# Layer-0 FFN input in full precision: latent half now written during normalisation from the PSUM scratch banks, with new semaphore waits on two engines

A Trainium2 kernel in raw Bass, reviewed for correctness before it was run.

## The reference

~~~python
import math
import jax, jax.numpy as jnp
from jax import lax
import numpy as np
D_MODEL = 1024
BATCH = 1
SEQ = 512
DEPTH = 2
CTX_LEN = 256
GRID_W = 64
MIX_WIDTH = D_MODEL
GLA_HEADS = 4
GLA_DV = MIX_WIDTH // 2 // GLA_HEADS
GLA_DK = GLA_DV // 2
GLA_RANK = 16
GLA_TAU = 16.0
GLA_CHUNK = 64
GLA_K_W = GLA_HEADS * GLA_DK
GLA_V_W = GLA_HEADS * GLA_DV
FOURIER_GROUPS = 4
FOURIER_WIDTH = MIX_WIDTH // 4
CONV_GROUPS = 4
CONV_WIDTH = MIX_WIDTH - GLA_V_W - FOURIER_WIDTH
CONV_K = 3
FFN_HIDDEN = -(-8 * D_MODEL // (3 * 256)) * 256
RMS_EPS = 1e-6
N_MOD = 6
STATE_COLS = GLA_K_W + GLA_V_W + 2 * GLA_RANK
IN_COLS = STATE_COLS + GLA_K_W + GLA_V_W + FOURIER_WIDTH + 3 * CONV_WIDTH
STATE_SPLITS = [GLA_K_W, GLA_K_W + GLA_V_W, GLA_K_W + GLA_V_W + GLA_RANK]
MAIN_SPLITS = [
    STATE_COLS,
    STATE_COLS + GLA_K_W,
    STATE_COLS + GLA_K_W + GLA_V_W,
    STATE_COLS + GLA_K_W + GLA_V_W + FOURIER_WIDTH,
    STATE_COLS + GLA_K_W + GLA_V_W + FOURIER_WIDTH + CONV_WIDTH,
    STATE_COLS + GLA_K_W + GLA_V_W + FOURIER_WIDTH + 2 * CONV_WIDTH,
]
kernel_name = "hybrid_gla_fourier_conv_dit_block"
def rmsnorm(x, g):
    xf = x.astype(jnp.float32)
    y = xf * lax.rsqrt(jnp.mean(xf * xf, axis=-1, keepdims=True) + RMS_EPS)
    return (y * g.astype(jnp.float32)).astype(x.dtype)
def modulate(h, shift, scale):
    return h * (1 + scale) + shift
def flip(t):
    return jnp.flip(t, axis=1)
def grid_pos_embed(n_tokens, dim, dtype):
    rows = n_tokens // GRID_W
    row = jnp.repeat(jnp.arange(rows, dtype=jnp.float32), GRID_W)
    col = jnp.tile(jnp.arange(GRID_W, dtype=jnp.float32), rows)
    quarter = dim // 4
    freqs = 1.0 / (10000.0 ** (jnp.arange(quarter, dtype=jnp.float32) / quarter))
    def enc(p):
        ang = p[:, None] * freqs[None, :]
        return jnp.concatenate([jnp.sin(ang), jnp.cos(ang)], axis=-1)
    return jnp.concatenate([enc(row), enc(col)], axis=-1).astype(dtype)
def gla_chunked(q, k, v, logg, s0, with_output=True):
    f32 = jnp.float32
    b, l, h, dk = k.shape
    dv = v.shape[-1]
    n = l // GLA_CHUNK
    k = k.astype(f32).reshape(b, n, GLA_CHUNK, h, dk)
    v = v.astype(f32).reshape(b, n, GLA_CHUNK, h, dv)
    g = jnp.cumsum(logg.astype(f32).reshape(b, n, GLA_CHUNK, h, dk), axis=2)
    g_last = g[:, :, -1]
    k_upd = k * jnp.exp(g_last[:, :, None] - g)
    ds = jnp.einsum('bnjhd,bnjhv->nbhdv', k_upd, v)
    decay = jnp.moveaxis(jnp.exp(g_last), 1, 0)
    def step(s, inp):
        dec, d = inp
        return dec[..., None] * s + d, s
    s_final, s_start = lax.scan(step, s0.astype(f32), (decay, ds))
    if not with_output:
        return None, s_final
    q = q.astype(f32).reshape(b, n, GLA_CHUNK, h, dk)
    g_mid = g[:, :, GLA_CHUNK // 2 - 1][:, :, None]
    scores = jnp.einsum('bnihd,bnjhd->bnhij', q * jnp.exp(g - g_mid), k * jnp.exp(g_mid - g))
    mask = jnp.tril(jnp.ones((GLA_CHUNK, GLA_CHUNK), dtype=bool))
    scores = jnp.where(mask, scores, 0.0)
    o_intra = jnp.einsum('bnhij,bnjhv->bnihv', scores, v)
    o_inter = jnp.einsum('bnihd,nbhdv->bnihv', q * jnp.exp(g), s_start)
    return (o_intra + o_inter).reshape(b, l, h, dv), s_final
def gla_state_inputs(p_state, w_dec_f, b_dec_f, w_dec_b, b_dec_b):
    k, v, lr_f, lr_b = jnp.split(p_state, STATE_SPLITS, axis=-1)
    b, l = k.shape[:2]
    k = k.reshape(b, l, GLA_HEADS, GLA_DK)
    v = v.reshape(b, l, GLA_HEADS, GLA_DV)
    logg_f = jax.nn.log_sigmoid((lr_f @ w_dec_f + b_dec_f).astype(jnp.float32)) / GLA_TAU
    logg_b = jax.nn.log_sigmoid((lr_b @ w_dec_b + b_dec_b).astype(jnp.float32)) / GLA_TAU
    return (k, v, logg_f.reshape(b, l, GLA_HEADS, GLA_DK), logg_b.reshape(b, l, GLA_HEADS, GLA_DK))
def zero_state(b):
    return jnp.zeros((b, GLA_HEADS, GLA_DK, GLA_DV), jnp.float32)
def fourier_mix(u):
    b, l, w = u.shape
    uf = u.astype(jnp.float32).reshape(b, l, FOURIER_GROUPS, w // FOURIER_GROUPS)
    y = jnp.fft.fft2(uf, axes=(1, 3), norm="ortho").real
    return y.reshape(b, l, w).astype(u.dtype)
def short_conv(b_gate, c_gate, u, conv_w, conv_b):
    z = c_gate * u
    zp = jnp.pad(z, ((0, 0), (1, 1), (0, 0)))
    y = conv_w[0] * zp[:, :-2] + conv_w[1] * zp[:, 1:-1] + conv_w[2] * zp[:, 2:] + conv_b
    return b_gate * y
def context_states(h, w_in, w_dec_f, b_dec_f, w_dec_b, b_dec_b):
    p_state = h @ w_in[:, :STATE_COLS]
    k, v, gf, gb = gla_state_inputs(p_state, w_dec_f, b_dec_f, w_dec_b, b_dec_b)
    s0 = zero_state(h.shape[0])
    _, s_f = gla_chunked(None, k, v, gf, s0, with_output=False)
    _, s_b = gla_chunked(None, flip(k), flip(v), flip(gb), s0, with_output=False)
    return s_f, s_b
def token_mixer(h, w_in, w_dec_f, b_dec_f, w_dec_b, b_dec_b, gla_norm_w, conv_w, conv_b, w_out, s_f0, s_b0):
    b, l, _ = h.shape
    p = h @ w_in
    p_state, q, r, u_four, b_gate, c_gate, u_conv = jnp.split(p, MAIN_SPLITS, axis=-1)
    k, v, gf, gb = gla_state_inputs(p_state, w_dec_f, b_dec_f, w_dec_b, b_dec_b)
    q = q.reshape(b, l, GLA_HEADS, GLA_DK) * (GLA_DK ** -0.5)
    o_f, s_f = gla_chunked(q, k, v, gf, s_f0)
    o_b, s_b = gla_chunked(flip(q), flip(k), flip(v), flip(gb), s_b0)
    o = o_f + flip(o_b)
    o = o * lax.rsqrt(jnp.mean(o * o, axis=-1, keepdims=True) + RMS_EPS)
    o = o * gla_norm_w.astype(jnp.float32).reshape(GLA_HEADS, GLA_DV)
    y_gla = o.reshape(b, l, GLA_V_W).astype(h.dtype) * jax.nn.silu(r)
    y_four = fourier_mix(u_four)
    y_conv = short_conv(b_gate, c_gate, u_conv, conv_w, conv_b)
    y = jnp.concatenate([y_gla, y_four, y_conv], axis=-1) @ w_out
    return y, s_f, s_b
def ffn_sublayer(x, shift, scale, gate, g_pre, g_post, w_ffn_in, w_ffn_out):
    h = modulate(rmsnorm(x, g_pre), shift, scale)
    a, u = jnp.split(h @ w_ffn_in, 2, axis=-1)
    y = (jax.nn.silu(a) * u) @ w_ffn_out
    return x + gate * rmsnorm(y, g_post)
def setup_inputs(seed: int = 0) -> dict:
    key = jax.random.key(seed)
    ks = jax.random.split(key, 24)
    f32 = jnp.float32
    D = D_MODEL
    def nrm(k, shape, scale):
        return jax.random.normal(k, shape, f32) * scale
    def gain(k, shape):
        return 1.0 + 0.05 * jax.random.normal(k, shape, f32)
    return {
        "x": nrm(ks[0], (BATCH, SEQ, D), 1.0),
        "c": nrm(ks[1], (BATCH, D), 1.0),
        "ctx": nrm(ks[2], (BATCH, CTX_LEN, D), 1.0),
        "c_ctx": nrm(ks[3], (D,), 1.0),
        "w_mod": nrm(ks[4], (DEPTH, D, N_MOD * D), 0.5 * D ** -0.5),
        "b_mod": nrm(ks[5], (DEPTH, N_MOD * D), 0.02),
        "g_mix_pre": gain(ks[6], (DEPTH, D)),
        "g_mix_post": gain(ks[7], (DEPTH, D)),
        "g_ffn_pre": gain(ks[8], (DEPTH, D)),
        "g_ffn_post": gain(ks[9], (DEPTH, D)),
        "w_in": nrm(ks[10], (DEPTH, D, IN_COLS), D ** -0.5),
        "w_dec_f": nrm(ks[11], (DEPTH, GLA_RANK, GLA_K_W), GLA_RANK ** -0.5),
        "b_dec_f": nrm(ks[12], (DEPTH, GLA_K_W), 0.1),
        "w_dec_b": nrm(ks[13], (DEPTH, GLA_RANK, GLA_K_W), GLA_RANK ** -0.5),
        "b_dec_b": nrm(ks[14], (DEPTH, GLA_K_W), 0.1),
        "gla_norm_w": gain(ks[15], (DEPTH, GLA_V_W)),
        "conv_w": nrm(ks[16], (DEPTH, CONV_K, CONV_WIDTH), CONV_K ** -0.5),
        "conv_b": nrm(ks[17], (DEPTH, CONV_WIDTH), 0.02),
        "w_out": nrm(ks[18], (DEPTH, MIX_WIDTH, D), MIX_WIDTH ** -0.5),
        "w_ffn_in": nrm(ks[19], (DEPTH, D, 2 * FFN_HIDDEN), D ** -0.5),
        "w_ffn_out": nrm(ks[20], (DEPTH, FFN_HIDDEN, D), FFN_HIDDEN ** -0.5),
    }
def reference(x, c, ctx, c_ctx, w_mod, b_mod, g_mix_pre, g_mix_post, g_ffn_pre, g_ffn_post,
              w_in, w_dec_f, b_dec_f, w_dec_b, b_dec_b, gla_norm_w, conv_w, conv_b, w_out,
              w_ffn_in, w_ffn_out):
    n_lat = x.shape[1]
    x = x + grid_pos_embed(n_lat, x.shape[-1], x.dtype)[None]
    xc = ctx
    for i in range(DEPTH):
        last = i == DEPTH - 1
        mod_lat = jnp.split((jax.nn.silu(c) @ w_mod[i] + b_mod[i])[:, None, :], N_MOD, axis=-1)
        mod_ctx = jnp.split((jax.nn.silu(c_ctx) @ w_mod[i] + b_mod[i])[None, None, :], N_MOD, axis=-1)
        mix_w = (w_in[i], w_dec_f[i], b_dec_f[i], w_dec_b[i], b_dec_b[i], gla_norm_w[i], conv_w[i], conv_b[i], w_out[i])
        h_lat = modulate(rmsnorm(x, g_mix_pre[i]), mod_lat[0], mod_lat[1])
        h_ctx = modulate(rmsnorm(xc, g_mix_pre[i]), mod_ctx[0], mod_ctx[1])
        if last:
            s_f, s_b = context_states(h_ctx, w_in[i], w_dec_f[i], b_dec_f[i], w_dec_b[i], b_dec_b[i])
        else:
            s0 = zero_state(xc.shape[0])
            y_ctx, s_f, s_b = token_mixer(h_ctx, *mix_w, s0, s0)
            xc = xc + mod_ctx[2] * rmsnorm(y_ctx, g_mix_post[i])
            xc = ffn_sublayer(xc, mod_ctx[3], mod_ctx[4], mod_ctx[5], g_ffn_pre[i], g_ffn_post[i], w_ffn_in[i], w_ffn_out[i])
        y_lat, _, _ = token_mixer(h_lat, *mix_w, s_f, s_b)
        x = x + mod_lat[2] * rmsnorm(y_lat, g_mix_post[i])
        x = ffn_sublayer(x, mod_lat[3], mod_lat[4], mod_lat[5], g_ffn_pre[i], g_ffn_post[i], w_ffn_in[i], w_ffn_out[i])
    return x
_drawn_inputs = setup_inputs
def setup_inputs(seed=0):
    import zlib
    import numpy as np
    out = dict(_drawn_inputs(seed))
    spreads = {}
    factors = {'ctx': 2.79,
     'c_ctx': 4.06,
     'g_mix_post': 3.214,
     'g_ffn_post': 3.18,
     'b_dec_f': 4.914,
     'b_dec_b': 4.862,
     'gla_norm_w': 5.357,
     'conv_b': 8.0}
    for name, (base, spread) in spreads.items():
        noise = np.random.default_rng([zlib.crc32(name.encode()), seed]).standard_normal(out[name].shape)
        drawn = base * np.exp(spread * noise) if base else spread * noise
        out[name] = __import__('jax').numpy.asarray(drawn.astype(out[name].dtype))
    for name, factor in factors.items():
        out[name] = (out[name] * factor).astype(out[name].dtype)
    return out
~~~

## The kernel before

This version gave wrong values:

~~~text
output 0 (1, 512, 1024): relative error 7.941e-01 (under 2e-2 is asked for); farthest at (0, 473, 340): 12.914027214050293 for -6.085704803466797
~~~

Parts that the change does not touch are left out, as marked.

~~~python
import itertools
from contextlib import ExitStack
import numpy as np
import concourse.bass as bass
from concourse import mybir
from concourse.alu_op_type import AluOpType as ALU
F32 = mybir.dt.float32
F32R = mybir.dt.float32r
I32 = mybir.dt.int32
ACT = mybir.ActivationFunctionType
P = 128
DEPTH, D, SEQ, CTX = 2, 1024, 512, 256
TOK = SEQ + CTX
KT = D // P
TT_ALL, TT_LAT = TOK // P, SEQ // P
HEADS, DK, DV, RANK, CHUNK = 4, 64, 128, 16, 64
HID = 2816 // P
BLOCKS = (8, 8, 6)
EPS = 1e-6
LN_SET = "natural_log_exp_and_others"
KW, VW, FW = HEADS * DK, HEADS * DV, 256
C_LR = KW + VW
C_Q = C_LR + 2 * RANK
C_R = C_Q + KW
C_F = C_R + VW
C_B, C_C, C_U = C_F + FW, C_F + 2 * FW, C_F + 3 * FW
W_IN = ([("lr", 0, C_LR)] + [("k", j, j * P) for j in range(2)] + [("v", j, KW + j * P) for j in range(4)]
# ... lines 28 to 30 left out
STATE_NAMES = ("lr", "k", "v")
STEPS = [(0, 4), (1, 5), (0, 5), (1, 4), (0, 0), (1, 3), (0, 1), (1, 2), (0, 2), (1, 1), (0, 3), (1, 0)]
GROUPS, MW = 3, 2048
MOD_UNIT = {(0, 0): "G0", (0, 1): "N0", (0, 2): "N0", (1, 0): "G0", (1, 1): "G0", (1, 2): "G0"}
X_PIECES = 2
PB, PG, PCW, PCB, PGN, PCOLS = 0, 48, 80, 86, 88, 92
FAST = 4
HALF = TOK // 2
LOW_P, LOW_S = (0, 1, 2, 5, 6), (3, 4)
WHOLE = {0: (1, 1), 1: (1, 2), 6: (2, 2)}
READ_ACT, READ_DVE = (0, 3), (1, 2, 4, 5, 6)
# ... lines 42 to 49 left out
def build_order():
# ... lines 51 to 57 left out
    order += [("nrm", 0, 0, s, k) for s in range(2) for k in range(KT)]
    order += [("head", -1, 1, j, s) for s in range(2) for j in range(2)]
    def tail(L, w):
        nxt = (L, 1) if w == 0 else (L + 1, 0)
# ... lines 62 to 73 left out
        if L == 0:
# ... lines 75 to 102 left out
            take(7)
            order.append(("head", L, w, 0, 0))
            order.append(("mean", L, w, 1))
            piece(7)
            steps("res", 1, range(KT))
            order.append(("head", L, w, 1, 0))
            steps("sq", 1, range(KT))
            if w:
                order.append(("keep", 1, 1))
            order.append(("rstd",) + nxt + (1,))
            steps("nrm", 1, range(KT))
            order.extend((("head", L, w, 0, 1), ("mturn", 1, w), ("head", L, w, 1, 1)))
        else:
            order.append(("mean", L, w, 0))
# ... lines 117 to 119 left out
            if more:
# ... lines 121 to 126 left out
                steps("nrm", 0, range(KT))
                order.extend((("head", L, w, 0, 0), ("head", L, w, 1, 0)))
            else:
                order.append(("send", 0))
    for L in range(DEPTH):
# ... lines 132 to 165 left out
        for a, tt in enumerate(tiles):
            order.append(("score", L, tt))
            if a == 0:
                order.append(("halves", L))
            if a + 1 < len(tiles):
                for g in (0, 1):
                    order.append(("gate", L, tiles[a + 1], g))
# ... lines 173 to 190 left out
ORDER = build_order()
# ... lines 192 to 210 left out
def tokens(L, name=None):
    return TOK if L == 0 or name in STATE_NAMES else SEQ
def segments(T):
    return [(0, SEQ, 0)] + ([(SEQ, TOK, 1)] if T > SEQ else [])
def parts(e):
# ... lines 216 to 221 left out
FULL = ("z", "turn", "suffix", "dstate", "four", "gate", "score", "o", "msq", "mean")
class Plan:
    def __init__(self):
# ... lines 225 to 227 left out
        for e in ORDER:
            kind, L = e[0], e[1]
            self.n0[e] = n
            n += len(chunks_of(e))
            units = []
            if kind == "modk" and e[3] == 0:
# ... lines 234 to 263 left out
            elif kind == "ffn_in":
                self.acc[e] = (used["A0"], used["A1"])
                used["A0"] += len(normal_pairs(L, e[2]))
                used["A1"] += len(normal_pairs(L, e[2]))
            elif kind == "fast":
                self.acc[e] = {u: used[u] for u in ("A0", "A1", "N0", "N1", "G0", "G1")}
# ... lines 270 to 288 left out
    def tile_turn(L, tt):
        return tiles_of(L).index(tt) % 2
PLAN = Plan()
PIECES = [e for e in ORDER if e[0] == "modk"]
PIECE = {e: i for i, e in enumerate(PIECES)}
MTURN = {e: i + 1 for i, e in enumerate(x for x in ORDER if x[0] == "mturn")}
LOW_V = (0, 3, 5, 7)
SQ, NRM, RES = ({e: i + 1 for i, e in enumerate(x for x in ORDER if x[0] == kind)} for kind in ("sq", "nrm", "res"))
YN = {e: i + 1 for i, e in enumerate(x for x in ORDER if x[0] == "res" and x[1] == 1 and x[4] % 2)}
IN_PSUM = (("mean", 0, 0, 0), ("mean", 0, 1, 0), ("rstd", 0, 1, 0), ("rstd", 1, 0, 0), ("rstd", 1, 1, 0))
RSTD = {e: i + 1 for i, e in enumerate(x for x in ORDER if x[0] in ("mean", "rstd"))}
LOWS = {e: i + 1 for own in (True, False)
        for i, e in enumerate(x for x in ORDER if x[0] == "nrm" and (x[4] in LOW_V) == own)}
def before_pre(e):
    return ("res",) + ((e[1], 0) if e[2] else (e[1] - 1, 1)) + e[3:]
HALF_SEQ, HALF_CTX = SEQ // 2 + 2, CTX // 2 + 2
# ... lines 305 to 308 left out
X_KEPT = (64, 160)
X_BACK = {(0, 0): 32, (0, 1): 64, (1, 0): 96}
CHUNKS = [c for e in ORDER for c in chunks_of(e)]
WIDTH = [width(c) for c in CHUNKS]
RAW, RING = 2, 4
N_CHUNKS = PLAN.total
FIRST_FFN = PLAN.n0[("ffn_in", 0, 0, 0)]
# ... lines 316 to 325 left out
def bass_hybrid_block(nc: bass.Bass, stream, pairs, modw, xT, pos_row, pos_col, cols, wdec, masks, mats, wide, x_keep, out):
    with ExitStack() as ctx:
        def sb(name, shape, dt=F32, stack=None):
            return (stack or ctx).enter_context(nc.sbuf_tensor(name, shape, dt))
        def sem(name):
            return ctx.enter_context(nc.semaphore(name))
# ... lines 332 to 360 left out
        modT = sb("modT", [P, 48, 2])
        coef = sb("coef", [P, DEPTH, 6, KT, 2])
        dec = sb("dec", [P, 12, 4])
        mix, ffn = ExitStack(), ExitStack()
# ... lines 365 to 398 left out
        with mix:
# ... lines 400 to 404 left out
            S = sb("S", [P, 2, 12, 2, DV], stack=mix)
# ... lines 406 to 417 left out
            with late:
                E = sb("E", [P, 2, 2, 3, 2, P], stack=late)
# ... lines 420 to 422 left out
        def ps(name, n):
            return ctx.enter_context(nc.psum_tensor(name, [P, n], F32))
        A = [ps("A0", 1024), ps("A1", 1024)]
        N = ps("N", 1024)
        G = [ps("G0", 512), ps("G1", 512)]
# ... lines 428 to 455 left out
        f_silu, f_gated = sem("f_silu"), sem("f_gated")
        t_sum, t_hi, t_lo, t1_moved, h_whole = sem("t_sum"), sem("t_hi"), sem("t_lo"), sem("t1_moved"), sem("h_whole")
        coef_step, mrow_ready, mod_turned = sem("coef_step"), sem("mrow_ready"), sem("mod_turned")
        ghi_ready, g_ready = sem("ghi_ready"), sem("g_ready")
# ... lines 460 to 462 left out
        def turn(L, tt):
            return tiles_of(L).index(tt) % 2
        def nth(L, tt):
            return 6 * L + tiles_of(L).index(tt)
        def lo_wait(eng, n):
            eng.wait_ge(lo_done, n + 1)
# ... lines 469 to 471 left out
        def proj(L, name, j):
            return ("proj", L, [w[:2] for w in W_IN].index((name, j)))
        def h_wait(eng, L, w, s, k):
            e = ("nrm", L, w, s, k)
            eng.wait_ge(hlo_ready_v if k in LOW_V else hlo_ready_p, LOWS[e])
        def unit_of(e):
            u = PLAN.before[e][0][0]
# ... lines 479 to 490 left out
        scaled = [A[0][:, 0:SEQ], A[1][:, 0:SEQ]]
        affine = {k: (N[:, 0:SEQ], A[1][:, 0:SEQ])[i % 2] for i, k in enumerate(LOW_V)}
        def affine_at(e):
            t0, t1, _ = span(e)
            return affine[e[4]] if ("rstd",) + e[1:4] in IN_PSUM and e[4] in LOW_V else y[:, e[4], t0:t1]
        def mod_bank(L, g):
            return G[0] if MOD_UNIT[L, g] == "G0" else N
# ... lines 498 to 550 left out
        BANKS = [N[:, 0:HALF], N[:, 512:512 + HALF], G[0][:, 0:HALF], G[1][:, 0:HALF],
                 A[0][:, 0:HALF], A[0][:, 512:512 + HALF], A[1][:, 0:HALF], A[1][:, 512:512 + HALF]]
        BANK_UNIT = ("N0", "N1", "G0", "G1", "A0", "A0", "A1", "A1")
        def block_of(q):
            return next(b for b in range(len(BLOCKS)) if q + FAST in fast_pairs(b))
        def in_block(q, pos):
            return 7 * (q + FAST - fast_pairs(block_of(q))[0]) + pos
# ... lines 558 to 564 left out
        def got(q, pos):
            return 2 * q + READ_ACT.index(pos) + 1
        def summed(q, pos):
            return 5 * q + READ_DVE.index(pos) + 1
        part, up = mrow[:, 0:HALF], ssq[:, 0:TOK]
        lo_half, hi_half = slice(0, HALF), slice(HALF, TOK)
        block = ctx.enter_context(nc.Block())
        @block.sync
        def _(sp):
            sp.dma_start(par[:, :], cols).then_inc(par_in, 16)
            sp.dma_start(one_d[:, :], wide[:, 256:384]).then_inc(one_in, 16)
            def piece(p):
                if apart(p):
                    sp.wait_ge(ylo_ready, 6 + len(tiles_of(1)))
                elif p >= KT:
                    sp.wait_ge(mod_used, max(q for q in range(p) if q % 2 == p % 2 and not apart(q) and not 2 <= q < KT) + 1)
# ... lines 581 to 605 left out
            for n in range(N_CHUNKS):
                while p < len(PIECES) and piece_before(p) <= n:
                    if PIECES[p] == ("modk", 1, 1, 0):
                        sp.wait_ge(f_used, 7 * (HID - FAST))
                    piece(p)
                    p += 1
                for b in range(len(BLOCKS)):
                    if n == n_out(b):
                        sp.wait_ge(lo_done, n)
# ... lines 615 to 636 left out
        def _(pool):
# ... lines 638 to 656 left out
            for e in ORDER:
# ... lines 658 to 662 left out
                if e[0] == "fold":
                    low_until(PLAN.n0[("wout", e[1])])
                    T = tokens(e[1])
# ... lines 666 to 669 left out
                if e[0] == "fast":
                    low_until(n_out(e[2]))
                    for pair in fast_pairs(e[2]):
                        q = pair - FAST
                        for pos in LOW_P:
# ... lines 675 to 679 left out
                            pool.tensor_tensor(lo, src, f_weight(w_hi, q, pos).bitcast(F32), ALU.subtract).then_inc(f_lo, 1)
                if e[0] == "nrm" and e[4] not in LOW_V:
                    low_until(PLAN.n0[e] + (RAW if PLAN.n0[e] == 0 else RING - 1))
                    k, (t0, t1, _) = e[4], span(e)
# ... lines 684 to 688 left out
        def _(pe):
# ... lines 690 to 707 left out
            H = (h_hi, h_lo)
            for e in ORDER:
# ... lines 710 to 716 left out
                        pe.wait_ge(csil_ready, 1)
                    pe.wait_ge(*piece_in(p))
                    for j in range(4):
                        mm = pe.matmul(dst[32 * j:32 * j + 32, 0:512], csil[:, k, :], piece_at(p)[:, 512 * j:512 * j + 512],
                                       start=(k == 0), stop=(k == KT - 1))
                    mm.then_inc(mod_used, 1)
                elif kind == "mturn":
                    if MTURN[e] == 1:
                        pe.wait_ge(ident_in, 16)
                    pe.wait_ge(mrow_ready, MTURN[e])
                    for b in range(4):
                        mm = pe.transpose(mod_bank(L, e[2])[:, b * P:(b + 1) * P], mrow[:, b * P:(b + 1) * P], ident[:, :])
                    mm.then_inc(mod_turned, 1)
                elif kind == "proj":
                    name, j, _ = W_IN[e[2]]
                    if e[2] < 2:
                        continue
                    unit_free(e)
                    lo_wait(pe, n0)
                    project(A[PLAN.acc[e]], n0, segments(tokens(L, name)), H).then_inc(chunk_used, 1)
                elif kind == "head":
                    w, j, s = e[2:]
                    to = ("ffn_in", L, 0, 0) if w == 0 else ("proj", L + 1, j)
                    n = PLAN.n0[to] + (j if w == 0 else 0)
                    pre = (L, 1) if w == 0 else (L + 1, 0)
                    dst = A[j if w == 0 else PLAN.acc[to]]
                    if s == 0:
                        if w == 0:
                            pe.wait_ge(free[f"A{j}"], PLAN.acc[to][j])
                        else:
                            unit_free(to)
                        lo_wait(pe, n)
                    m = project(dst, n, [parts(("nrm",) + pre)[s]], H, ready=lambda k: h_wait(pe, *pre, s, k))
                    if s == len(parts(("nrm",) + pre)) - 1:
                        m.then_inc(chunk_used, 1)
                elif kind == "late":
                    unit_free(e)
                    lo_wait(pe, n0)
                    src, K = (H, KT) if e[2] == 0 else ((g_hi, g_lo), BLOCKS[2])
                    project(A[e[3] % 2], n0, [parts(e)[1]], src, K=K).then_inc(chunk_used, 1)
                elif kind == "z":
                    tt = e[2]
                    unit_free(e)
                    read_out(pe, proj(L, "lr", 0))
                    pe.wait_ge(lr_ones, L + 1)
                    pe.wait_ge(wd_in, 16 * (L + 1))
                    pe.matmul(unit_of(e), lrT[0:33, tt * P:(tt + 1) * P], wd[:, :],
                              start=True, stop=True).then_inc(full["z"], 1)
                elif kind == "turn":
                    unit_free(e)
                    j = e[2]
                    src = kT[:, j, :] if j < 2 else vst[:, j % 2, :]
                    read_out(pe, proj(L, *(("k", j) if j < 2 else ("v", j - 2))))
                    for tt in range(TT_ALL):
                        m = pe.transpose(G[tt // 4][:, (tt % 4) * P:(tt % 4 + 1) * P], src[:, tt * P:(tt + 1) * P], ident[:, :])
                    m.then_inc(full["turn"], 1)
                elif kind == "suffix":
                    g, tt = STEPS[e[2]]
                    unit_free(e)
                    if PLAN.full[e] == 1:
                        pe.wait_ge(consts_in, 16 * 4)
                    read_out(pe, ("z", L, tt))
                    pe.matmul(N[:, 512:512 + KW], mat[:, 512 + g * P:512 + (g + 1) * P], ls[:, tt, g * KW:(g + 1) * KW],
                              start=True, stop=True)
                    for pr in range(2):
# ... lines 782 to 877 left out
                elif kind == "wout":
                    pe.wait_ge(four_lo, 2 * (L + 1))
                    pe.wait_ge(conv_ready, 2 * (L + 1))
                    def ready(k):
                        if k == 0:
                            pe.wait_ge(ylo_ready, 6 * L + len(tiles_of(L)))
                    with pe.Fori(0, KT // 4, 1) as i:
                        for j in range(4):
# ... lines 886 to 888 left out
                elif kind == "ffn_in":
                    first = 4 if e[2] == 0 else 0
                    def ffn_chunk(j, i=None):
                        pe.wait_ge(lo_done, (0 if i is None else 4 * i) + (n0 + j + 1))
                        pe.wait_ge(free[f"A{j % 2}"], (0 if i is None else 2 * i) + (PLAN.acc[e][j % 2] + j // 2))
                        project(A[j % 2], n0 + j, segments(tokens(L)), H).then_inc(chunk_used, 1)
                    for j in range(2, first):
                        ffn_chunk(j)
                    with pe.Fori(0, (2 * len(normal_pairs(L, e[2])) - first) // 4, 1) as i:
                        for j in range(first, first + 4):
                            ffn_chunk(j, i)
                elif kind == "fast":
                    moving = [h_block(0, 0), h_block(1, 0), t_block(2), h_block(0, 1), t_block(3), h_block(1, 1), t_block(4)]
                    def product(q, pos):
# ... lines 903 to 912 left out
                        if pos in LOW_S:
                            pe.wait_ge(f_lo_v, 2 * q + LOW_S.index(pos) + 1)
                        else:
                            pe.wait_ge(f_lo, 5 * q + LOW_P.index(pos) + 1)
                        wh, wl, (hi, lo) = f_weight(w_hi, q, pos), f_weight(w_lo, q, pos), moving[pos]
                        for k in range(4):
# ... lines 919 to 931 left out
                elif kind == "ffn_out":
                    last = 1 + HID * L + sum(BLOCKS[:e[2] + 1])
                    pe.wait_ge(g_ready, last - 1)
                    ranges = segments(tokens(L)) if e[2] < 2 else [parts(e)[0]]
                    def ready(k):
                        if k == BLOCKS[e[2]] - 1:
# ... lines 938 to 963 left out
        def _(act):
# ... lines 965 to 979 left out
            def normalise(e, used):
                u, b = PLAN.before[used][0]
                to = rstd_at(e)
                if e in IN_PSUM:
                    link(act.activation(to, to, ACT.Ln, bias=eps[:, 0:1]))
                else:
                    act.activation(to, sum_bank(e), ACT.Ln, bias=eps[:, 0:1]).then_inc(free[u], 1)
                    act.wait_ge(free[u], b + 1)
                act.activation(to, to, ACT.Exp, scale=-0.5).then_inc(rstd_ready, 1)
# ... lines 989 to 1052 left out
            for e in ORDER:
                kind, L = e[0], e[1]
                n0, nc_ = PLAN.n0[e], len(chunks_of(e))
                if kind == "modk":
                    if e[3] == KT - 1:
# ... lines 1058 to 1065 left out
                elif kind == "proj":
                    name, j, _ = W_IN[e[2]]
                    T = tokens(L, name)
# ... lines 1069 to 1090 left out
                elif kind == "z":
# ... lines 1092 to 1094 left out
                    link(act.activation(zs[:, b, :], zs[:, b, :], ACT.Exp))
                    act.activation(zs[:, b, :], zs[:, b, :], ACT.Ln, bias=1.0).then_inc(zln_ready, 1)
                elif kind == "turn":
                    j = e[2]
# ... lines 1099 to 1130 left out
                elif kind == "gate":
# ... lines 1132 to 1135 left out
                    if nth(L, tt) - 6 * L >= 2:
                        act.wait_ge(full["o"], 6 * L + tiles_of(L).index(tt) - 1)
                    elif tiles_of(L).index(tt) == 0:
                        read_out(act, ("dstate", L, 11))
                        act.wait_ge(conv_f, 2 * (L + 1))
# ... lines 1141 to 1144 left out
                elif kind == "o":
                    b = turn(L, e[2])
                    act.wait_ge(full["o"], PLAN.full[e])
                    if tiles_of(L).index(e[2]) >= 1:
                        act.wait_ge(full["msq"], nth(L, e[2]))
                    act.activation(osq[:, :].rearrange("p (q r) -> p q r", q=2), o_all(b, 0), ACT.Square).then_inc(osq_ready, 1)
                    if 1 <= tiles_of(L).index(e[2]) < 3:
                        for j in range(2):
                            high(PLAN.n0[("wout", L)] + 2 * tiles_of(L).index(e[2]) - 2 + j)
                elif kind == "msq":
                    b = turn(L, e[2])
                    q = nth(L, e[2])
                    act.wait_ge(full["msq"], PLAN.full[e])
                    if tiles_of(L).index(e[2]) >= 2:
                        act.wait_ge(ylo_ready, q - 1)
                    flat = rb[:, b, :, :].rearrange("p (q r) t -> p q (r t)", q=2)
                    link(act.activation(flat, o_all(b, 1), ACT.Ln, bias=eps[:, 0:1]))
                    act.activation(flat, flat, ACT.Exp, scale=-0.5).then_inc(orstd_ready, 1)
                    act.wait_ge(yg_ready, q + 1)
                    act.activation(y_all(h_hi, e[2]), rb[:, b, :, :].rearrange("p (q r) t -> p q r t", q=2), ACT.Copy).then_inc(yhi_ready, 1)
                elif kind == "wout":
                    act.wait_ge(ylo_ready, 6 * L + len(tiles_of(L)))
                    for k in range(0, KT, 4):
                        act.dma_start(x[:, k:k + 4, :], x_keep[:, k:k + 4, :]).then_inc(x_back, 16)
                    with act.Fori(0, KT // 4, 1) as i:
                        for j in range(4):
                            high(n0 + j + RING, i)
                elif kind == "ffn_in" and L == 0:
                    act.preload_act_table_set("silu_and_others")
                    for q in range(FAST):
                        c = n0 + 2 * q
                        if q < 2:
                            high(c + RING)
                        elif q == 2:
                            first_hi(0, 0)
                        act.wait_ge(chunk_used, c + 1)
                        act.wait_ge(g_ready, q + 1)
                        act.activation(sil[:, 0:TOK], A[0][:, 0:TOK], ACT.Silu).then_inc(free["A0"], 1)
                        if q == 0:
                            act.wait_ge(hlo_ready_v, LOWS[("nrm", 0, 1, 1, LOW_V[-1])])
                            for k in LOW_V:
                                for t0, t1, v in segments(TOK):
                                    act.activation(y[:, k, t0:t1], y[:, k, t0:t1], ACT.Identity,
                                                   bias=coef[:, 0, 3, k, v:v + 1]).then_inc(h_whole, 1)
                        if q < 2:
                            high(c + 1 + RING)
                        elif q == 3:
                            first_hi(0, 2)
                        act.wait_ge(free["A1"], PLAN.acc[e][1] + q + 1)
                        act.activation(g_hi[:, q:q + 1, :], sqb[:, 0:1, :], ACT.Copy).then_inc(ghi_ready, 1)
                        if q >= 2:
                            first_hi(0, 2 * q - 3)
                        for j in ((), (1, 3, 2, 4), (), ())[q]:
                            act.wait_ge(t_sum, {1: 1, 3: 2, 2: 3, 4: 4}[j])
                            act.activation(T_hi[j][:, :, :], T_f[j], ACT.Copy).then_inc(t_hi, 1)
                elif kind == "fast":
                    for pair in fast_pairs(e[2]):
                        fast_pair(e[2], pair - FAST, pair == fast_pairs(e[2])[-1])
                elif kind == "ffn_in":
                    T, nb = tokens(L), BLOCKS[e[2]]
                    p0 = HID * L + e[3]
                    if e[2] == 0:
                        act.preload_act_table_set("silu_and_others")
                    with act.Fori(0, nb // 2, 1) as i:
                        for q in range(2):
                            c = n0 + 2 * q
                            high(c + RING, i)
                            act.wait_ge(chunk_used, 4 * i + (c + 1))
                            act.wait_ge(g_ready, 2 * i + (p0 + q + 1))
                            act.activation(sil[:, 0:T], A[0][:, 0:T], ACT.Silu).then_inc(free["A0"], 1)
                            high(c + 1 + RING, i)
                            act.wait_ge(free["A1"], 2 * i + (PLAN.acc[e][1] + q + 1))
                            act.activation(g_hi[:, bass.ds(2 * i + q, 1), 0:T], sqb[:, 0:1, 0:T], ACT.Copy).then_inc(ghi_ready, 1)
                elif kind == "ffn_out" and n0 + KT + RING > N_CHUNKS:
# ... lines 1219 to 1233 left out
                            high(n0 + j + RING, i, width=WIDTH[n0] if e[2] == 2 else None)
                elif kind == "ahead":
                    high(PLAN.n0[("late",) + e[1:]] + RING)
                elif kind == "mean":
                    if e[2] and e[3] == 0:
                        act.preload_act_table_set(LN_SET)
                    act.wait_ge(full["mean"], PLAN.full[e])
                    normalise(e, e)
                elif kind == "sq":
                    s, k = e[3:]
                    t0, t1, _ = span(e)
                    first = e[1] == 0 and e[2] == 0
                    if first and s:
                        act.wait_ge(ctx_in, 16)
                    act.wait_ge(xnew_ready, k + 1 if first else KT + RES[before_pre(e)])
                    if s and k:
                        act.wait_ge(sq_used, SQ[e] - min(k, 4))
                    elif SQ[e] > 2:
                        act.wait_ge(sq_used, SQ[e] - 2)
                    act.activation(sq_at(e), x[:, k, t0:t1], ACT.Square).then_inc(sq_ready, 1)
                elif kind == "rstd":
                    act.wait_ge(sq_used, SQ[("sq",) + e[1:] + (KT - 1,)])
                    normalise(e, ("sq",) + e[1:] + (0,))
                elif kind == "nrm":
                    k, (t0, t1, v) = e[4], span(e)
                    act.wait_ge(haff_ready, NRM[e])
                    dst = h_hi if k in LOW_V else y
                    m = act.activation(dst[:, k, t0:t1], affine_at(e), ACT.Identity, bias=coef[:, L, 3 * e[2], k, v:v + 1])
                    if k not in LOW_V:
                        link(m)
                        m = act.activation(h_hi[:, k, t0:t1], y[:, k, t0:t1], ACT.Copy)
                    m.then_inc(hhi_ready, 1)
                elif e == ("head", -1, 1, 0, 0):
                    for j in range(RAW, RING):
                        high(j)
                elif kind == "keep":
                    s = e[2]
                    t0, t1, _ = parts(("nrm", L, 0))[s]
                    act.wait_ge(xnew_ready, KT + RES[("res", 0, 1, s, KT - 1)])
                    for k in range(0, KT, 4):
                        act.dma_start(x_keep[:, k:k + 4, t0:t1], x[:, k:k + 4, t0:t1]).then_inc(x_kept, 16)
                elif kind == "send":
                    for k in range(0, KT, 2):
                        act.wait_ge(xnew_ready, KT + RES[("res", 1, 1, 0, k + 1)])
                        act.dma_start(out[:, k:k + 2, :], x[:, k:k + 2, 0:SEQ]).then_inc(out_sent, 16)
                    act.wait_ge(out_sent, 16 * (KT // 2))
        @block.vector
        def _(dve):
            steps = [0]
            def link(ins):
                steps[0] += 1
                ins.then_inc(dve_step, 1)
                dve.wait_ge(dve_step, steps[0])
            marks = itertools.count()
            def marked(done):
                m = next(marks)
                dve.memset(mark[:, m:m + 1], 0.0).then_inc(done, 1)
            dve.memset(eps[:, :], EPS).then_inc(eps_set, 1)
            dve.memset(csil[:, :, :], 0.0).then_inc(csil_zero, 1)
            dve.memset(coef[:, 0, 0, 0, :], 0.0).then_inc(g_ready, 1)
            def gather(L, g):
                a, b = 16 * g, 16 * g + 16
                src = mod_bank(L, g)[:, 0:512].rearrange("p (m r) -> p m r", r=32)
                for v in range(2):
                    m = dve.tensor_tensor(modT[:, a:b, v], src[:, :, v], col(L, PB + a, b - a), ALU.add)
                return m
            def coefficients(L, a, b):
                for w in range(a // KT, b // KT):
                    src = modT[:, w * KT:(w + 1) * KT, :]
                    for v in range(2):
                        if w % 3 == 0:
                            m = dve.tensor_copy(coef[:, L, w, :, v], src[:, :, v])
                        else:
                            gain = col(L, PG + KT * {1: 0, 2: 1, 4: 2, 5: 3}[w], KT)
                            m = dve.scalar_tensor_tensor(coef[:, L, w, :, v], src[:, :, v], 1.0 if w % 3 == 1 else 0.0,
                                                         gain, ALU.add, ALU.mult)
                m.then_inc(coef_step, 1)
# ... lines 1311 to 1388 left out
            for e in ORDER:
# ... lines 1390 to 1405 left out
                elif kind == "proj":
                    name, j, _ = W_IN[e[2]]
                    T = tokens(L, name)
# ... lines 1409 to 1418 left out
                    if name == "b":
                        read_out(dve, proj(L, "u", j))
                        for t0, t1, _ in segments(T):
                            tap = [col(L, PCW + 2 * w + j) for w in range(3)]
                            link(dve.tensor_scalar(cv[:, t0:t1], cgz[:, j, t0:t1], tap[1], col(L, PCB + j), ALU.mult, ALU.add))
# ... lines 1424 to 1463 left out
                elif kind == "four":
                    tt = e[2]
                    q = 6 * L + tiles_of(L).index(tt)
                    ab = [t[:, 0:4, :].rearrange("p a b -> p (a b)")[:, tt * 512:(tt + 1) * 512] for t in (h_hi, h_lo)]
                    dve.wait_ge(ab_hi, q + 1)
                    m = dve.tensor_tensor(ab[1], unit_of(e), ab[0].bitcast(F32), ALU.subtract)
                    m.then_inc(free[PLAN.before[e][0][0]], 1)
                elif kind == "dft":
                    T = tokens(L)
# ... lines 1473 to 1495 left out
                elif kind == "gate":
                    tt, g = e[2], e[3]
                    b = turn(L, tt)
                    if tiles_of(L).index(tt) == 0 and g == 0:
                        link(dve.memset(Pm[:, :, :, :, :, :], 0.0))
                    read_out(dve, e)
# ... lines 1502 to 1505 left out
                elif kind == "score":
                    b = turn(L, e[2])
                    dve.wait_ge(full["score"], PLAN.full[e])
                    if tiles_of(L).index(e[2]) >= 2:
                        dve.wait_ge(full["o"], nth(L, e[2]) - 1)
                    for hp in range(2):
# ... lines 1512 to 1591 left out
                elif kind == "ffn_in" and L == 0:
                    for q in range(FAST):
# ... lines 1594 to 1603 left out
                        if q == 0:
                            dve.wait_ge(hhi_ready, NRM[("nrm", 0, 1, 1, KT - 1)])
                            dve.wait_ge(h_whole, 2 * len(LOW_V))
                            dve.wait_ge(x_kept, 96)
                            dve.wait_ge(mod_used, PIECE[("modk", 1, 0, KT - 1)] + 1)
# ... lines 1609 to 1627 left out
                            dve.wait_ge(free["A0"], 2 * i + (PLAN.acc[e][0] + q + 1))
                            dve.wait_ge(chunk_used, 4 * i + (n0 + 2 * q + 2))
                            dve.tensor_tensor(sil[:, 0:T], sil[:, 0:T], A[1][:, 0:T], ALU.mult).then_inc(free["A1"], 1)
                            dve.wait_ge(ghi_ready, 2 * i + (p0 + q + 1))
                            gp = bass.ds(2 * i + q, 1)
                            dve.tensor_tensor(g_lo[:, gp, 0:T], sqb[:, 0:1, 0:T], g_hi[:, gp, 0:T].bitcast(F32),
                                              ALU.subtract).then_inc(g_ready, 1)
                elif kind == "res":
                    w, s, k = e[2:]
                    t0, t1, v = span(e)
                    if k == 0:
                        if (L, w) in X_BACK:
                            dve.wait_ge(x_back, X_BACK[L, w])
                        dve.wait_ge(rstd_ready, RSTD[("mean", L, w, s)])
                    gate = coef[:, L, 3 * w + 2, k, v:v + 1]
                    mean = ("mean", L, w, s)
                    if mean in IN_PSUM:
                        link(dve.scalar_tensor_tensor(scaled[k % 2], y[:, k, t0:t1], gate, rstd_at(mean), ALU.mult, ALU.mult))
                        dve.tensor_tensor(x[:, k, t0:t1], scaled[k % 2], x[:, k, t0:t1], ALU.add).then_inc(xnew_ready, 1)
                    else:
                        if e in YN:
                            dve.wait_ge(yn_ready, YN[e])
                        else:
                            link(dve.tensor_tensor(y[:, k, t0:t1], y[:, k, t0:t1], rstd[:, t0:t1], ALU.mult))
                        dve.scalar_tensor_tensor(x[:, k, t0:t1], y[:, k, t0:t1], gate, x[:, k, t0:t1], ALU.mult,
                                                 ALU.add).then_inc(xnew_ready, 1)
                elif kind == "nrm":
                    w, s, k = e[2:]
                    t0, t1, v = span(e)
                    if k == 0:
                        dve.wait_ge(rstd_ready, RSTD[("rstd", L, w, s)])
                    at = ("rstd", L, w, s)
                    dve.scalar_tensor_tensor(affine_at(e), x[:, k, t0:t1], coef[:, L, 3 * w + 1, k, v:v + 1],
                                             rstd_at(at), ALU.mult, ALU.mult).then_inc(haff_ready, 1)
                    for j in ((k - 1, k) if k == KT - 1 else (k - 1,)):
                        if j in LOW_V:
                            dve.wait_ge(hhi_ready, NRM[("nrm", L, w, s, j)])
                            dve.scalar_tensor_tensor(h_lo[:, j, t0:t1], affine_at(e[:4] + (j,)), coef[:, L, 3 * w, j, v:v + 1],
                                                     h_hi[:, j, t0:t1].bitcast(F32), ALU.add,
                                                     ALU.subtract).then_inc(hlo_ready_v, 1)
                    if k == KT - 1 and at in IN_PSUM:
                        marked(free["G1"])
                        before = ("mean", L, w - 1, 0) if w else ("mean", L - 1, 1, 0)
                        if before in IN_PSUM:
                            marked(free["N0"])
def stream_layout(a):
    out = np.zeros((N_CHUNKS, P, 1024), np.float32)
    ang = lambda n: 2 * np.pi * (np.outer(np.arange(n), np.arange(n)) % n) / n
    dft = {}
    for n in (SEQ, CTX):
        s = 1.0 / np.sqrt(n * 64.0)
        dft[n] = (np.cos(ang(n)) * s, -np.sin(ang(n)) * s)
    def tile(w, k0, K, m):
        return w[k0 * P:(k0 + K) * P, m:m + P].reshape(K, P, -1).transpose(1, 0, 2)
    for e in ORDER:
        for i, c in enumerate(chunks_of(e)):
            dst = out[PLAN.n0[e] + i]
            if c[0] == "dft":
                n, tts, h = (SEQ, (c[1],), HALF_SEQ) if c[1] < 4 else (CTX, (0, 1), HALF_CTX)
                for i, (s, q) in enumerate(itertools.product(tts, range(2))):
                    dst[:, i * h:(i + 1) * h] = dft[n][q][s * P:(s + 1) * P, 0:h]
                continue
            name = {"in": "w_in", "out": "w_out", "fin": "w_ffn_in", "fout": "w_ffn_out"}[c[0]]
            w = a[name][c[1]]
            k0, K = (c[3], c[4]) if c[0] == "fout" else (0, KT)
            m = c[2] if c[0] == "in" else c[2] * P
            dst[:, 0:K * P] = tile(w, k0, K, m).reshape(P, K * P)
    return out
def pair_layout(a):
    out = np.zeros((HID - FAST, P, 2, KT, P), np.float32)
    for q, p in enumerate(range(FAST, HID)):
        for j in range(2):
            m = (p + j * HID) * P
            out[q, :, j] = a["w_ffn_in"][0][:, m:m + P].reshape(KT, P, P).transpose(1, 0, 2)
    return out.reshape(HID - FAST, P, 2, KT * P)
def mod_layout(a):
    out = np.zeros((len(PIECES), P, 4, 4, P), np.float32)
    for (_, L, g, k), dst in zip(PIECES, out):
        w = a["w_mod"][L][k * P:(k + 1) * P, MW * g:MW * (g + 1)].reshape(P, 4, 4, P)
        dst[...] = w.transpose(0, 2, 1, 3)
    return out.reshape(len(PIECES), P, MW)
def constants():
    t = np.arange(P)
# ... lines 1711 to 1726 left out
    row, c = np.repeat(np.arange(rows, dtype=np.float32), 64), np.tile(np.arange(64, dtype=np.float32), rows)
# ... lines 1728 to 1734 left out
def kernel(**inputs):
# ... lines 1736 to 1766 left out
    args = [nc.dram_tensor(k, v.shape, _mybir.dt.from_np(v.dtype), kind="ExternalInput").ap() for k, v in arrays.items()]
    args.append(nc.dram_tensor("x_keep", (P, KT, TOK), F32, kind="Internal").ap())
    args.append(nc.dram_tensor("out_0_dram", (P, KT, SEQ), F32, kind="ExternalOutput").ap())
# ... lines 1770 to 1774 left out
~~~

## The change

The fast FFN of layer 0 needs the whole modulated input in `y`. For the latent tokens of the `LOW_V` slices, however, the scaled value sits in PSUM scratch (`affine`) and never reached `y`. The change has the scalar engine write `y` from that scratch with the shift added, right after it makes `h_hi`. The later in-place pass then covers only the context tokens. New waits on `h_whole` keep the vector engine and the tensor engine from reusing a scratch bank before this extra read has finished.

~~~diff
--- before.py
+++ after.py
@@ -745,8 +745,10 @@
                             pe.wait_ge(free[f"A{j}"], PLAN.acc[to][j])
                         else:
                             unit_free(to)
                         lo_wait(pe, n)
+                    if e == ("head", 0, 0, 1, 0):
+                        pe.wait_ge(h_whole, len(LOW_V))
                     m = project(dst, n, [parts(("nrm",) + pre)[s]], H, ready=lambda k: h_wait(pe, *pre, s, k))
                     if s == len(parts(("nrm",) + pre)) - 1:
                         m.then_inc(chunk_used, 1)
                 elif kind == "late":
@@ -1182,9 +1184,9 @@
                         act.activation(sil[:, 0:TOK], A[0][:, 0:TOK], ACT.Silu).then_inc(free["A0"], 1)
                         if q == 0:
                             act.wait_ge(hlo_ready_v, LOWS[("nrm", 0, 1, 1, LOW_V[-1])])
                             for k in LOW_V:
-                                for t0, t1, v in segments(TOK):
+                                for t0, t1, v in segments(TOK)[1:]:
                                     act.activation(y[:, k, t0:t1], y[:, k, t0:t1], ACT.Identity,
                                                    bias=coef[:, 0, 3, k, v:v + 1]).then_inc(h_whole, 1)
                         if q < 2:
                             high(c + 1 + RING)
@@ -1262,8 +1264,11 @@
                     if k not in LOW_V:
                         link(m)
                         m = act.activation(h_hi[:, k, t0:t1], y[:, k, t0:t1], ACT.Copy)
                     m.then_inc(hhi_ready, 1)
+                    if e[1:4] == (0, 1, 0) and k in LOW_V:
+                        act.activation(y[:, k, t0:t1], affine_at(e), ACT.Identity,
+                                       bias=coef[:, L, 3, k, v:v + 1]).then_inc(h_whole, 1)
                 elif e == ("head", -1, 1, 0, 0):
                     for j in range(RAW, RING):
                         high(j)
                 elif kind == "keep":
@@ -1656,8 +1661,10 @@
                     t0, t1, v = span(e)
                     if k == 0:
                         dve.wait_ge(rstd_ready, RSTD[("rstd", L, w, s)])
                     at = ("rstd", L, w, s)
+                    if e[1:4] == (0, 1, 0) and k in LOW_V[2:]:
+                        dve.wait_ge(h_whole, LOW_V.index(k) - 1)
                     dve.scalar_tensor_tensor(affine_at(e), x[:, k, t0:t1], coef[:, L, 3 * w + 1, k, v:v + 1],
                                              rstd_at(at), ALU.mult, ALU.mult).then_inc(haff_ready, 1)
                     for j in ((k - 1, k) if k == KT - 1 else (k - 1,)):
                         if j in LOW_V:
@@ -1665,8 +1672,10 @@
                             dve.scalar_tensor_tensor(h_lo[:, j, t0:t1], affine_at(e[:4] + (j,)), coef[:, L, 3 * w, j, v:v + 1],
                                                      h_hi[:, j, t0:t1].bitcast(F32), ALU.add,
                                                      ALU.subtract).then_inc(hlo_ready_v, 1)
                     if k == KT - 1 and at in IN_PSUM:
+                        if e[1:4] == (0, 1, 0):
+                            dve.wait_ge(h_whole, 3)
                         marked(free["G1"])
                         before = ("mean", L, w - 1, 0) if w else ("mean", L - 1, 1, 0)
                         if before in IN_PSUM:
                             marked(free["N0"])
~~~

## The check

The check is the build for the chip, then a run in the instruction-level simulator with its race detector on. The run must end, and the outputs must be finite and agree with the reference within bounds. The ways it can end:

A. it passes
B. a data race: two accesses to the same memory (SBUF, PSUM or DRAM) that nothing orders, a PSUM bank conflict among them
C. a semaphore race: a wait that different increments can meet, or an increment or clear that is not ordered with a wait and can change what the wait sees
D. deadlock or hang: instructions wait on each other for ever, whether the build finds the cycle, the simulator stops, or the run times out
E. NaN or inf turns up in an output or on the way
F. wrong values: finite, but they differ from the reference by more than the check allows
G. a read of memory that was never written or still holds another tile's data, or an access out of bounds
H. the build refuses the kernel: no space, an operand or instruction that the hardware rules do not allow, or a check of the builder such as low-precision accumulation
I. the chip stops the program with an error

## The review, before the run

**What was wrong before.** `("rstd", 0, 1, 0)` is in `IN_PSUM`, so `affine_at` sends `LOW_V = (0, 3, 5, 7)` of the latent segment to PSUM. The old pass added the bias to a `y` that still held mixer output. Now `y = affine + bias`, the same formula the other k use. The context segment is not in `IN_PSUM`, so `segments(TOK)[1:]` still finds its affine value in `y`. The values look right.

**Counts of `h_whole`.** There are four increments in `nrm` (0,1,0) and four in the `q == 0` pass, all from the scalar engine in program order. The existing `dve.wait_ge(h_whole, 2 * len(LOW_V))` still asks for 8 and gets 8. The new waits are 1, 2, 3 and 4, so none is met by the wrong increment.

**Reuse of the scratch banks.** `affine` gives k=0 and k=5 the bank `N[:, 0:SEQ]`, and k=3 and k=7 the bank `A[1][:, 0:SEQ]`.
- The vector write for k=5 waits for 1, which is the read of k=0. The write for k=7 waits for 2, which is the read of k=3. Both are right.
- `free["N0"]` is marked after `h_whole >= 3`, so the read of k=5 is finished. Right.
- The tensor engine starts `("head", 0, 0, 1, 0)` in `A[1]` after `h_whole >= 4`, so the read of k=7 is finished. The earlier `("head", 0, 0, 0, 0)` uses `A[0]`, which is not scratch for affine.

**Deadlock.** Each awaited scalar read needs only `haff_ready` of its own k, which the vector engine has already issued. At k=5 it waits for work on k=0, and at k=7 for work on k=3 and then k=5. The tensor wait sits after all of these. No cycle.

**Writes to `y`.** The residual step of the same tokens reads `y` on the vector engine under `link`. The later `haff_ready` therefore orders that read before the new write. The FFN sums read `y` after `h_whole >= 8`. No other access to those columns is visible in between.

**Least trusted place: two engines reading one bank.** In `nrm` the scalar engine issues the `h_hi` activation with `then_inc(hhi_ready, 1)`. It then immediately reads `affine_at(e)` a second time for `y`. The vector engine is released by that same `hhi_ready`: `dve.wait_ge(hhi_ready, NRM[("nrm", L, w, s, j)])`. It then reads `affine_at(e[:4] + (j,))` for `h_lo`.

For k=0 both instructions stream columns 0–511 of the first bank of `N` on all 128 partitions. Nothing orders them, because `h_whole` is not awaited before the `h_lo` read. The wait for 1 comes only at k=5, and `h_lo` of j=0 runs at k=1. The same holds for j=3 (run at k=4), j=5 (at k=6) and j=7 (at k=7, before the wait for 3). That makes four unordered pairs.

Before the change each bank had one scalar read that finished before `hhi_ready`, so the pair was ordered. The Trainium skill's page "PSUM — Partial Sum Buffer" says that two engines on the same bank and quadrant at once collide, scalar read against vector read included. The added waits protect against overwriting the scratch, but not against this. Waiting for `h_whole` before `h_lo` would close it, as would writing `y` before `hhi_ready` is raised.

The open question is whether the detector reports a read against a read. If it counts only pairs with a write, the version should pass.

**Other points.** Shapes agree: [128, 512] in and out, with a [128, 1] fp32 bias. The destination is SBUF fp32. Nothing unwritten is read in the code shown. `Identity` is already used in this step.

Chances: A 39%, B 49%, C 2%, D 2%, E 1%, F 5%, G 1%, H 1%, I 0%.

Forecast: B

## The result

The version failed with a data race.

~~~text
PsumBankConflict: PSUM bank conflict (core 0): DVE READ(N) and the earlier Activation READ(N) both use PSUM bank 4, partitions 0-31, and nothing orders them: the earlier instruction is Activation instruction #249 and engine DVE is only synchronized with Activation instructions through #248. Two engines may not access one 2048-byte PSUM bank within the same 32-partition quadrant at the same time, reads included and whether or not their bytes overlap (here partitions 0-127 on Activation and 0-127 on DVE): the bank is one single-ported RAM per partition and the hardware does not arbitrate. On trn2 the NEFF runs to completion and NRT reports TRAINIUM_NC_ERROR_TYPE_PSUM_COLLISION (NRT_EXEC_COMPLETED_WITH_ERR, code 1004), a colliding read can return corrupted data and a colliding Activation or DVE write is mostly dropped; measured for every pairing of a PE write, an Activation read or write and a DVE read or write in one block, clean across quadrants and across banks. Order the two with a semaphore wait, or put them on different banks. (neuron-cc's scheduler fences such pairs, in a pass concourse does not run; Tile serializes the accesses to each PSUM bank.)
Prior Instruction I-9560 : ACT Activation out=[dt.float32@y_set:[[6144, 128], [1, 512]]] in=[dt.float32@N_set:[[1024, 128], [1, 512]], dt.float32@coef_set+48:[[192, 128], [1, 1]], 1, 0] func=ActivationFunctionType.Identity  update:S[h_whole]++1
Current Instruction I-11746 : DVE TensorScalarPtr wait:S[hhi_ready]>=17 out=[dt.float32r@h_lo_set:[[6144, 128], [1, 512]]] in=[dt.float32@N_set:[[1024, 128], [1, 512]], dt.float32@coef_set+48:[[192, 128], [1, 1]], dt.float32@h_hi_set:[[6144, 128], [1, 512]]] op0=AluOpType.add reverse0=False op1=AluOpType.subtract reverse1=False apply_transpose=False is_tensor_scalar_addr=False is_scalar_tensor_tensor=True is_tensor_tensor_scan=False negate_second_output=False  update:S[hlo_ready_v]++1
~~~

## The repair

A later version passed the same check. Against the failing version:

~~~diff
--- before.py
+++ after.py
@@ -1663,18 +1663,20 @@
                         dve.wait_ge(rstd_ready, RSTD[("rstd", L, w, s)])
                     at = ("rstd", L, w, s)
                     if e[1:4] == (0, 1, 0) and k in LOW_V[2:]:
                         dve.wait_ge(h_whole, LOW_V.index(k) - 1)
                     dve.scalar_tensor_tensor(affine_at(e), x[:, k, t0:t1], coef[:, L, 3 * w + 1, k, v:v + 1],
                                              rstd_at(at), ALU.mult, ALU.mult).then_inc(haff_ready, 1)
                     for j in ((k - 1, k) if k == KT - 1 else (k - 1,)):
                         if j in LOW_V:
                             dve.wait_ge(hhi_ready, NRM[("nrm", L, w, s, j)])
+                            if e[1:4] == (0, 1, 0):
+                                dve.wait_ge(h_whole, LOW_V.index(j) + 1)
                             dve.scalar_tensor_tensor(h_lo[:, j, t0:t1], affine_at(e[:4] + (j,)), coef[:, L, 3 * w, j, v:v + 1],
                                                      h_hi[:, j, t0:t1].bitcast(F32), ALU.add,
                                                      ALU.subtract).then_inc(hlo_ready_v, 1)
                     if k == KT - 1 and at in IN_PSUM:
                         if e[1:4] == (0, 1, 0):
                             dve.wait_ge(h_whole, 3)
                         marked(free["G1"])
                         before = ("mean", L, w - 1, 0) if w else ("mean", L - 1, 1, 0)
                         if before in IN_PSUM:
~~~

## Why

**The fault.** In `nrm` (0,1,0) the scalar engine now reads the scratch of each `LOW_V` slice twice. The first read makes `h_hi` and raises `hhi_ready` through `m.then_inc(hhi_ready, 1)`. The second is the new line `act.activation(y[:, k, t0:t1], affine_at(e), ACT.Identity,`, which raises `h_whole`.

The vector engine reads the same scratch for `h_lo`, and only `dve.wait_ge(hhi_ready, NRM[("nrm", L, w, s, j)])` guards that read. This semaphore does not wait for the second scalar read, so that read and the vector read are unordered.

**How the message arises.** Sixteen `nrm` steps of (0,0) come first, so `S[hhi_ready]>=17` is the step (0,1,0,0), that is k=0. The operands agree:
- `N_set` at offset 0 is `affine[0]`.
- `coef_set+48` is row 3, k=0, v=0, since 3 × 8 × 2 = 48.
- `A0` and `A1` hold two banks each, so the start of `N` is bank 4 if banks are given out in code order.

Activation #249 is the new `y` write, as its `S[h_whole]++1` shows. The vector engine is synchronised only through #248, which by code order is the `h_hi` activation. It issues the `h_lo` read for j=0 in its trip k=1, before any wait on `h_whole`. The first such wait, for 1, comes at k=5.

The same gap exists for the other three slices. `h_lo` of j=3 runs at k=4 with no `h_whole` wait behind it. `h_lo` of j=5 runs at k=6 after a wait for 1, where 3 would be needed. `h_lo` of j=7 runs at k=7 after a wait for 2, where 4 would be needed. The wait for 3 follows it. The run reported only the first pair, so the other three rest on the code.

**The repair.** It adds `dve.wait_ge(h_whole, LOW_V.index(j) + 1)` before the `h_lo` read. The scalar engine raises `h_whole` once per slice in the order 0, 3, 5, 7. The waits for 1, 2, 3 and 4 therefore each name the `y` write of their own slice.

This is a cure: the vector read now starts only after the second scalar read of that slice's scratch has finished. It closes no cycle, because that scalar read directly follows, with no wait of its own, the `h_hi` activation that the vector engine already awaits. The `if e[1:4] == (0, 1, 0):` line limits the wait to the one step that has the second read.

**What the repair does not touch.** The waits added by the change stay. They protect the scratch against overwriting and early release, which is a different hazard. On the vector engine they are now implied: j=0 waits for 1 before k=5 writes, j=3 waits for 2 before k=7 writes, and j=7 waits for 4 before `free["G1"]` and `free["N0"]` are marked. The wait `pe.wait_ge(h_whole, len(LOW_V))` has nothing to do with this message.

**Not settled.** The report of the failing version shows the race and no comparison of its values. The repaired version passed, which supports the new formula for `y`. The time the added wait costs is not shown. Raising `hhi_ready` only after the `y` write for these slices should also order the pair; not run.

## On a chip

It can do harm: the Trainium skill's page "PSUM — Partial Sum Buffer" records that overlapping scalar and vector reads of one bank and quadrant raise `PSUM_COLLISION` (status 1004) and that colliding reads mostly return wrong data, which here could spoil `h_lo` or `y`. The code makes overlap likely, because the `h_hi` activation's completion releases the vector read while the second scalar read is next in its own queue, but no chip run of this kernel is shown.

## The review in hindsight

The review named the cause and chose the right letter. The deciding step was to ask what `hhi_ready` proves once a second scalar read follows it: "The vector engine is released by that same `hhi_ready`". It then listed the trip in which each `h_lo` read runs, found four unordered pairs, and the first of them, k=0 in the first bank of `N`, is the reported one. One of its two suggested cures, "Waiting for `h_whole` before `h_lo`", is the repair.

It left 39% for a pass because a detector might ignore two reads. The check names a PSUM bank conflict under B, and the page it cited already counts scalar read against vector read as a collision, so that doubt deserved less weight.

## What to carry to other kernels

When a second read of a PSUM bank is added after an instruction that already raises a semaphore, look up every waiter on that semaphore: it no longer means that the engine has finished with the bank. Check reads against reads from two engines as well as writes against reads, because one bank and quadrant may not be used by both at once. Waits that protect a scratch bank from being overwritten need not order its other readers, so count the awaited value at each read separately.
